# A change to a kernel

A Trainium2 kernel in Tile. Each change is traced through the code before it is run; then its result is given, and at the end why.

## The inputs

From the reference program:

~~~python
D_MODEL = 1024
BATCH = 1
SEQ = 256
DEPTH = 1
MEM_LEN = 256
MEM_HEADS = 4
MEM_HEAD_DIM = D_MODEL // MEM_HEADS
A_HEADS = 8
A_HEAD_DIM = 64
A_WIDTH = A_HEADS * A_HEAD_DIM
MOBA_BLOCK = 256
MOBA_TOPK = 3
B_HEADS = 4
B_QK_DIM = 64
B_V_DIM = 2 * B_QK_DIM
B_QK_WIDTH = B_HEADS * 2 * B_QK_DIM
B_WIDTH = B_HEADS * B_V_DIM
MIX_WIDTH = A_WIDTH + B_WIDTH
IN_WIDTH = 3 * A_WIDTH + 2 * B_QK_WIDTH + B_WIDTH
IN_SPLITS = [A_WIDTH, 2 * A_WIDTH, 3 * A_WIDTH, 3 * A_WIDTH + B_QK_WIDTH, 3 * A_WIDTH + 2 * B_QK_WIDTH]
N_ATT_HEADS = A_HEADS + B_HEADS
REL_BUCKETS = 32
REL_MAX_DIST = 128
D_FF = -(-8 * D_MODEL // (3 * 256)) * 256
Q_BLOCK = 128
EPS = 1e-6
NEG_INF = -1e30
DEPTH_2 = 2
HEAD_DIM = 64
ATTN_Q_HEADS = 8
ATTN_KV_HEADS = 2
ATTN_GROUP = ATTN_Q_HEADS // ATTN_KV_HEADS
WINDOW = 128
ATTN_BLOCK = 128
ROPE_THETA = 10000.0
ATTN_WIDTH = ATTN_Q_HEADS * HEAD_DIM
KV_WIDTH = ATTN_KV_HEADS * HEAD_DIM
CONV_WIDTH = D_MODEL // 2
SHORT_CONV_K = 3
GLA_HEADS = 4
def setup_inputs(seed=0):
    out = dict(first_inputs(seed))
    for name, value in second_inputs(seed + 1).items():
        if name != "x":
            out[name + "_2"] = value
    return out
def setup_inputs(seed=0):
    import zlib
    import numpy as np
    out = dict(_drawn_inputs(seed))
    spreads = {}
    factors = {'moba_out_g': 3.037,
     'diff_subln_g': 3.437,
     'cross_norm_g': 8.0,
     'mem_norm_g': 8.0,
     'ffn_norm_g': 3.022,
     'ffn_conv_b_2': 3.083,
     'ple_norm_2': 5.677,
     'hy_q_norm_2': 8.0,
     'hy_k_norm_2': 8.0,
     'gla_gate_bias_2': 2.961,
     'gla_o_norm_2': 3.019,
     'hy_sinks_2': 6.493}
    for name, (base, spread) in spreads.items():
        noise = np.random.default_rng([zlib.crc32(name.encode()), seed]).standard_normal(out[name].shape)
        drawn = base * np.exp(spread * noise) if base else spread * noise
        out[name] = __import__('jax').numpy.asarray(drawn.astype(out[name].dtype))
    for name, factor in factors.items():
        out[name] = (out[name] * factor).astype(out[name].dtype)
    return out
~~~

## The kernel

This version passes the check below. Parts that the changes do not touch are left out, as marked.

~~~python
import math
from contextlib import ExitStack
import numpy as np
import concourse.bass as bass
import concourse.tile as tile
from concourse import mybir
from concourse._compat import with_exitstack
F32 = mybir.dt.float32
F32R = mybir.dt.float32r
I32 = mybir.dt.int32
AF = mybir.ActivationFunctionType
ALU = mybir.AluOpType
AX = mybir.AxisListType
PSUM = bass.MemoryType.PSUM
DRAM = bass.MemoryType.DRAM
P = 128
D = 1024
S = 256
DFF = 2816
EPS = 1e-6
NEG = -1e30
LAMBDA_INIT = 0.8 - 0.6 * math.exp(-0.3 * 0)
MAGIC = 12582912.0
# ... lines 24 to 26 left out
LEVELS = (64, 32, 16, 8, 4, 2, 1)
# ... lines 28 to 30 left out
    tri = (t[None, :] >= t[:, None]).astype(np.float32) / 16.0
    win = np.where(np.concatenate([t[None, :] > t[:, None], t[None, :] <= t[:, None]], 1), 0.0, NEG).astype(np.float32)
    lvl = np.zeros((P, len(LEVELS), 64), np.int32)
# ... lines 34 to 48 left out
def body(ctx: ExitStack, tc: tile.TileContext, a, out):
    nc = tc.nc
    const = ctx.enter_context(tc.tile_pool(name="const", bufs=1))
    wp = ctx.enter_context(tc.tile_pool(name="wp", bufs=3))
    s4 = ctx.enter_context(tc.tile_pool(name="s4", bufs=22))
    t2 = ctx.enter_context(tc.tile_pool(name="t2", bufs=10))
    sm = ctx.enter_context(tc.tile_pool(name="sm", bufs=3))
    ps = ctx.enter_context(tc.tile_pool(name="ps", bufs=4, space=PSUM))
    pa = ctx.enter_context(tc.tile_pool(name="pa", bufs=3, space=PSUM))
    po = ctx.enter_context(tc.tile_pool(name="po", bufs=1, space=PSUM))
    dr = ctx.enter_context(tc.tile_pool(name="dr", bufs=1, space=DRAM))
    uid = [0]
    def nm(p):
        uid[0] += 1
        return f"{p}{uid[0]}"
    def T4(dt=F32):
        return s4.tile([P, 1024], dt, tag="s4", name=nm("a"))
    def T4k(dt=F32):
        return T4(dt).rearrange("p (k t) -> p k t", k=4)
    def T2(dt=F32):
        return t2.tile([P, 512], dt, tag="t2", name=nm("t"))
    def SM(n, tag):
        return sm.tile([P, n], F32, tag=tag, name=nm(tag))
    def BM():
        return ps.tile([P, 512], F32, tag="mm", name=nm("mm"))
    def BA():
        return pa.tile([P, 512], F32, tag="at", name=nm("at"))
    def BO():
        return po.tile([P, 512], F32, tag="ob", name=nm("ob"))
    def bc(ap, shape):
        return ap.to_broadcast(shape)
    small = nc.gpsimd.dma_start
    ident = const.tile([P, P], F32, name="ident")
    nc.sync.dma_start(ident, a["c_ident"])
    def vec(ap):
        return ap.rearrange("(k p) -> k p", p=P)
    def row_bcast(ap, n):
        return ap.rearrange("(o n) -> o n", o=1).to_broadcast([P, n])
    def columns(dst, aps, dma=small):
        raw, o = const.tile([P, P], F32, tag="rows", bufs=4, name=nm("rows")), 0
        for ap in aps:
            dma(raw[o:o + ap.shape[0], :], ap)
            o += ap.shape[0]
        def finish():
            b = BA()
            nc.tensor.transpose(b[:, :o], raw[:o, :], ident[:o, :o])
            nc.vector.tensor_copy(dst, b[:, :o])
        return finish
    gain = {}
    def gains(items, dma=small):
        tl = const.tile([P, sum(ap.shape[0] for _, ap in items)], F32, name=nm("gain"))
        o = 0
        for n, ap in items:
            gain[n] = tl[:, o:o + ap.shape[0]]
            o += ap.shape[0]
        return columns(tl, [ap for _, ap in items], dma)
    ones = const.tile([P, P], F32, name="ones")
    nc.gpsimd.memset(ones, 1.0)
    warm = const.tile([P, 1], F32, name="warm")
    def table(func):
        nc.scalar.activation(warm, ones[:, :1], func)
    table(AF.Sqrt)
    XT = const.tile([P, 8, S], F32, name="XT")
    xin = a["x"][0].rearrange("(t p) d -> p t d", p=P)
    xtok = [T4().rearrange("p (t d) -> p t d", t=2) for _ in range(2)]
    nc.sync.dma_start(xtok[0], xin[:, :, :512])
    gains([("mix", vec(a["mix_norm_g"][0]))], nc.sync.dma_start)()
    tri = const.tile([P, P], F32, name="tri")
    win = const.tile([P, S], F32, name="win")
    lvl = const.tile([P, len(LEVELS), 64], I32, name="lvl")
    gmoba = const.tile([P, 512], F32, name="gmoba")
    gsub = const.tile([P, P], F32, name="gsub")
    ggla = const.tile([P, 256], F32, name="ggla")
    gq = const.tile([P, 64], F32, name="gq")
    gk = const.tile([P, 64], F32, name="gk")
    FC = const.tile([P, 2, 4, 44], F32, name="FC")
    plan = []
    def plan_F(groups, k0s=(0, 4), nk=8):
        for k0 in k0s:
            for cols in groups:
                segs, o = [], 0
                for src, c0, wd in cols:
                    segs.append((src, k0, c0, wd, o))
                    o += wd
                plan.append((segs, min(4, nk - k0), o))
    def plan_T(src, c0, W, nk=8):
        plan_F([[(src, c0, W)]], range(0, nk, 4), nk)
    def plan_all():
        def one(src, c0):
            plan_F([[(src, c0, 512)]])
        def both(src, order=(0, 4)):
            plan_F([[(src, 0, 512)], [(src, 512, 512)]], order)
        def ffn(up, gate0, down):
            for j in range(0, DFF, 256):
                plan_F([[(gate0[0], gate0[1] + j, 256), (up[0], up[1] + j, 256)]])
            for half in range(2):
                plan_F([[(down, half * 512, 512)]], range(0, 22, 4), 22)
        src = a["w_in"][0]
# ... lines 147 to 156 left out
        src = a["hy_w_in_2"][0]
# ... lines 158 to 174 left out
    raws, parts = {}, {}
    loads, copies, splits = [0], [0, 0], [0, 0]
    def load(part=None):
        c = loads[0]
        if c == len(plan):
            return
        segs, nk, W = plan[c]
        if part in (None, 0):
            raws[c] = wp.tile([P, 4, 512], F32, tag="wr", name=nm("wr"))
        if part in (None, 3):
            loads[0] += 1
        for src, k0, c0, wd, o in segs:
            if part is not None:
                c0, wd, o = c0 + part * P, P, part * P
            nc.sync.dma_start(
                raws[c][:, :nk, o:o + wd],
                src[k0 * P:(k0 + nk) * P, c0:c0 + wd].rearrange("(k p) c -> p k c", p=P),
            )
    def split_first(f):
        if f == 0:
            parts[0] = tuple(wp.tile([P, 4, 512], F32R, tag=g, name=nm(g)) for g in ("wh", "wl"))
        split(*(z[:, :, f * P:(f + 1) * P] for z in (raws[0], *parts[0])))
        if f == 3:
            copies[0] = splits[0] = 1
            load()
    def step(at):
        c, k = at
        at[:] = [c, k + 1] if k + 1 < plan[c][1] else [c + 1, 0]
        return c, k, plan[c][2]
    def copy_next():
        if copies[0] < len(plan):
            c, k, W = step(copies)
            if k == 0:
                parts[c] = tuple(wp.tile([P, 4, 512], F32R, tag=g, name=nm(g)) for g in ("wh", "wl"))
            nc.scalar.copy(parts[c][0][:, k, :W], raws[c][:, k, :W])
    def split_next():
        if splits[0] < len(plan):
            if copies == splits:
                copy_next()
            c, k, W = step(splits)
            wh, wl = parts[c]
            nc.vector.tensor_sub(wl[:, k, :W], raws[c][:, k, :W], wh[:, k, :W])
            if splits[1] == 0:
                load()
    use = [0]
    def take():
        use[0] += 1
        return parts[use[0] - 1]
    lag = [0.0]
    def ease(n):
        lag[0] = min(lag[0] + n, 5)
    def ahead(q):
        i = use[0] - 1
        if i == 0:
            return
        cum = [sum(x[1] for x in plan[:c]) for c in (i + 2, i + 3)]
        goal = cum[0] + (q + 1) * (cum[1] - cum[0]) // 4 - max(4 - i, 0) - int(lag[0])
        lag[0] = max(lag[0] - 0.34, 0)
        while sum(x[1] for x in plan[:splits[0]]) + splits[1] < goal:
            split_next()
            if copies == splits and splits[1]:
                copy_next()
    def split(src, hi, lo):
        nc.scalar.copy(hi, src)
        nc.vector.tensor_sub(lo, src, hi)
    later = []
    def after(n, f):
        later.append([n, f])
    def quarter():
        for x in list(later):
            x[0] -= 1
            if x[0] <= 0:
                later.remove(x)
                x[1]()
    def flush():
        while later:
            quarter()
    side = []
    def tick():
        while side:
            try:
                next(side[0])
                return
            except StopIteration:
                side.pop(0)
    def drain():
        while side:
            tick()
    def group_F(h, groups=1, k0s=(0, 4), nk=8, done=None, late=0):
        banks = [[BM() for _ in range(2)] for _ in range(groups)]
        n, tot = [[0, 0] for _ in range(groups)], nk * 6
        for k0 in k0s:
            if groups > 1 and k0 != k0s[0]:
                drain()
            kn = min(4, nk - k0)
            for g in range(groups):
                wh, wl = take()
                for f in range(4):
                    ahead(f)
                    b = f // 2
                    dst = banks[g][b][:, (f % 2) * S:(f % 2) * S + S]
                    for k in range(kn):
                        hi, lo = h[k0 + k]
                        for w, x in ((wh, hi), (wh, lo), (wl, hi)):
                            nc.tensor.matmul(dst, w[:, k, f * P:(f + 1) * P], x, start=n[g][b] == 0, stop=n[g][b] == tot - 1)
                            n[g][b] += 1
                    quarter()
                    if f % 2 and done and k0 == k0s[-1]:
                        if late:
                            after(late, lambda i=2 * g + b, bank=banks[g][b]: done(i, bank))
                        else:
                            done(2 * g + b, banks[g][b])
                    tick()
        return banks
    def group_T(h, W, nk=8):
# ... lines 290 to 307 left out
    def new_h():
        hs = []
        for _ in range(2):
            hi, lo = T4k(F32R), T4k(F32R)
            hs += [(hi[:, k, :], lo[:, k, :]) for k in range(4)]
        return hs
    def transposes(src, kp):
        b = v3(BA(), 2)
        for j in range(2):
            for t in range(2):
                nc.tensor.transpose(b[:, j, t * P:(t + 1) * P], src[:, t, (kp * 2 + j) * P:(kp * 2 + j + 1) * P], ident)
        return b
    def trans_in(src, h, half, kp, gn):
        b, k0 = transposes(src, kp), half * 4 + kp * 2
        for j in range(2):
            nc.scalar.activation(h[k0 + j][0], b[:, j, :], AF.Copy, scale=gn[:, k0 + j:k0 + j + 1])
        for j in range(2):
            nc.vector.scalar_tensor_tensor(h[k0 + j][1], b[:, j, :], gn[:, k0 + j:k0 + j + 1], h[k0 + j][0], ALU.mult, ALU.subtract)
    def sumsq(src, ss, half):
        for t in range(2):
            junk = T2()
            nc.scalar.activation(junk, src[:, t, :], AF.Square, accum_out=ss[:, half * 2 + t:half * 2 + t + 1])
    def rsqrt_mean(ss, n, width, tag=None, r=None):
        v, q = SM(n, "v"), SM(n, "q")
        r = SM(n, tag) if r is None else r
        nc.vector.tensor_scalar(v, ss, 1.0 / width, EPS, ALU.mult, ALU.add)
        nc.scalar.activation(q, v, AF.Sqrt)
        nc.vector.reciprocal(r, q)
        nc.vector.tensor_mul(q, r, r)
        nc.vector.tensor_mul(q, q, v)
        nc.vector.tensor_scalar(q, q, -0.5, 1.5, ALU.mult, ALU.add)
        nc.vector.tensor_mul(r, r, q)
        return r
    def rstd_of(ss, tag):
        s = SM(2, "ssum")
        nc.vector.tensor_add(s, ss[:, 0:2], ss[:, 2:4])
        return rsqrt_mean(s, 2, D, tag)
    def row_tile(tag="rbc"):
        return sm.tile([P, S], F32, tag=tag, bufs=2, name=nm(tag))
    def row_scale(r, rb):
        b = BA()
        for t in range(2):
            dg = T2()
            nc.vector.tensor_scalar(dg[:, :P], ident, r[:, t:t + 1], None, ALU.mult)
            nc.tensor.matmul(b[:, t * P:(t + 1) * P], ones, dg[:, :P], start=True, stop=True)
        nc.vector.tensor_copy(rb, b[:, :S])
    def squares(scale=None):
        acc, end = T2(), []
        def square(i):
# ... lines 357 to 369 left out
        def total():
            b = BA()
            for t in range(2):
                for i, z in enumerate((acc[:, :S], end[0][:, :S], end[0][:, S:])):
                    nc.tensor.matmul(b[:, t:t + 1], z[:, t * P:(t + 1) * P], ones[:, :1], start=i == 0, stop=i == 2)
            return b[:, :2]
        return square, total
    def add_in(i, bank):
        xs = XT[:, 2 * i:2 * i + 2, :].rearrange("p k t -> p (k t)")
        nc.vector.tensor_add(xs, bank, xs)
    def split_x(h, i, g):
        for k in (2 * i, 2 * i + 1):
            hi, lo = h[k]
            nc.scalar.activation(hi, XT[:, k, :], AF.Copy, scale=g[:, k:k + 1])
            nc.vector.scalar_tensor_tensor(lo, XT[:, k, :], g[:, k:k + 1], hi, ALU.mult, ALU.subtract)
    def residual(h, nk, then, order=(0, 4)):
        def done(i, bank):
            ease(1 if nk == 8 else 2)
            add_in(i, bank)
            then(i)
            if i == 1:
                table(AF.Sqrt)
        if nk == 8:
            group_F(h, 2, order, nk, done=done)
        else:
            for half in range(2):
                group_F(h, 1, range(0, nk, 4), nk, done=lambda i, b: done(half * 2 + i, b))
    def norm_hook(g):
        h = new_h()
        square, total = squares()
        def hook(i):
            split_x(h, i, g)
            square(i)
        return h, total, hook
    def norm_rest(total, rows=True, at=(4, 7)):
        rs, rbc = SM(2, "rs"), row_tile() if rows else None
        after(at[0], lambda: rsqrt_mean(total(), 2, D, r=rs))
        if rows:
            after(at[1], lambda: row_scale(rs, rbc))
        return rs, rbc
    def v3(b, n):
        return b.rearrange("p (j t) -> p j t", j=n)
    def rb2(rb, n=2):
        return rb.unsqueeze(1).to_broadcast([P, n, S])
    h, ss = new_h(), SM(4, "ss")
    load(0)
    load(1)
    nc.sync.dma_start(xtok[1], xin[:, :, 512:])
    load(2)
    load(3)
    load()
    load()
    tab = const.tile([64, 12], F32, name="tab")
    nc.gpsimd.memset(tab[32:33], NEG)
    oneh, lamr = T2(), T2()
    small(tab[:32], a["rel_bias_table"])
    small(oneh[:33, :384], a["c_onehot"])
    small(lamr[:, :256], row_bcast(a["diff_lambda"][0].rearrange("a b -> (a b)"), 256))
    rs, rbc = SM(2, "rs"), row_tile()
    def x_in(i):
        b = transposes(xtok[i // 2], i % 2)
        nc.vector.tensor_copy(XT[:, 2 * i:2 * i + 2, :], b)
        split_x(h, i, gain["mix"])
    x_in(0)
    x_in(1)
    split_first(0)
    def start():
        for f in (1, 2, 3):
            split_first(f)
            if f > 1:
                x_in(f)
            yield
        for _ in range(4):
            split_next()
        for half in range(2):
            sumsq(xtok[half], ss, half)
        s = SM(2, "ssum")
        nc.vector.tensor_add(s, ss[:, 0:2], ss[:, 2:4])
        rsqrt_mean(s, 2, D, r=rs)
        yield
        yield
        yield
        row_scale(rs, rbc)
        yield
        bias_rows()
        yield
        more_gains()
        yield
        lambdas()
    side.append(start())
    bias = []
    def bias_rows():
        rb_ps = BA()
        nc.tensor.matmul(rb_ps[:12, :384], tab[:33, :], oneh[:33, :384], start=True, stop=True)
        rrow = T2()
        nc.vector.tensor_scalar(rrow[:12, :384], rb_ps[:12, :384], 8.0, None, ALU.mult)
        for g in range(3):
            skew = dr.tile([4, P, 384], F32, name=nm("skew"))
            small(skew, rrow[4 * g:4 * g + 4, :384].unsqueeze(1).to_broadcast([4, P, 384]))
            bias.append(T4k())
            small(bias[g], bass.AP(skew.tensor, skew.offset + 127, [[383, P], [P * 384, 4], [1, S]]))
    small(gmoba, row_bcast(a["moba_out_g"][0], 512))
    small(gsub, row_bcast(a["diff_subln_g"][0], P))
    more_gains = gains([("mem", vec(a["mem_norm_g"][0])), ("cross", vec(a["cross_norm_g"][0])), ("ffn", vec(a["ffn_norm_g"][0])),
           ("fin", vec(a["final_norm_g"]))]
          + [(f"{k}{i}", vec(a[f"{k}_norm_2"][i])) for i in range(2) for k in ("mix", "ffn", "ple")]
          + [("hyc", a["hy_conv_w_2"][0].rearrange("t (k p) -> (t k) p", p=P))])
    def scaled(dst, bank, rb, n, scale=None):
        if scale is None:
            nc.vector.tensor_mul(dst, v3(bank, n), rb2(rb, n))
        else:
            nc.vector.scalar_tensor_tensor(dst, v3(bank, n), scale, rb2(rb, n), ALU.mult, ALU.mult)
    def proj_F(h, rb, scale=None, late=0):
        o = T4k()
        group_F(h, done=lambda b, bank: scaled(o[:, 2 * b:2 * b + 2, :], bank, rb, 2, scale), late=late)
        return o
    def proj_T(h, W, r):
        banks = group_T(h, W)
        o = T4()[:, :2 * W].rearrange("p (t w) -> p t w", t=2)
        for t in range(2):
            nc.scalar.activation(o[:, t, :], banks[t][:, :W], AF.Copy, scale=r[:, t:t + 1])
        return o
    def half_rows(tl, hd):
        return tl[(hd % 2) * 64:(hd % 2) * 64 + 64, hd // 2, :]
    def scores(t, heads, qf, kf, bf, init, nmx, sums):
        n = S if t else P
        per = 512 // n
        heads = sorted(heads, key=lambda x: x % 2)
        outs = {}
        for h0 in range(0, len(heads), per):
            hs = heads[h0:h0 + per]
            b = BA()
            for j, hd in enumerate(hs):
                nc.tensor.matmul(b[:, j * n:(j + 1) * n], qf(hd)[:, t * P:(t + 1) * P], kf(hd)[:, :n],
                                 start=True, stop=True)
            lg = T2()
            for j, hd in enumerate(hs):
                nc.vector.tensor_tensor_reduce(
                    lg[:, j * n:(j + 1) * n], b[:, j * n:(j + 1) * n], bf(hd)[:, S - n:], -0.125,
                    init(hd), ALU.add, ALU.min, nmx[:, hd:hd + 1])
            for j, hd in enumerate(hs):
                nc.scalar.activation(lg[:, j * n:(j + 1) * n], lg[:, j * n:(j + 1) * n], AF.Exp, scale=-1.0,
                                     bias=nmx[:, hd:hd + 1], accum_out=sums[:, hd:hd + 1])
                outs[hd] = lg[:, j * n:(j + 1) * n]
        return outs
    def probs_T(t, probs):
        nb = 2 if t else 1
        per = 4 // nb
        heads, outs = list(probs), {}
        for h0 in range(0, len(heads), per):
            hs = heads[h0:h0 + per]
            b = BA()
            for j, hd in enumerate(hs):
                for s in range(nb):
                    c = (j * nb + s) * P
                    nc.tensor.transpose(b[:, c:c + P], probs[hd][:, s * P:(s + 1) * P], ident)
            pt, n = T2(), len(hs) * nb * P
            nc.scalar.copy(pt[:, :n], b[:, :n])
            for j, hd in enumerate(hs):
                outs[hd] = [pt[:, (j * nb + s) * P:(j * nb + s + 1) * P] for s in range(nb)]
        return outs
    def trans_out(src, hs, t):
        b = v3(BA(), 4)
        for k in range(4):
            nc.tensor.transpose(b[:, k, :], src[:, k * P:(k + 1) * P], ident)
        hi, lo = hs
        split(b, hi[:, :, t * P:(t + 1) * P], lo[:, :, t * P:(t + 1) * P])
    def attend(score, mid, vf, dv, post, dst):
        def pv(ob, pts):
            for hd, blocks in pts.items():
                for s, pt in enumerate(blocks):
                    nc.tensor.matmul(ob[:, hd * dv:(hd + 1) * dv], pt, vf(hd, s), start=s == 0, stop=s == len(blocks) - 1)
        st = [(SM(8, "nmx"), SM(8, "sums"), SM(8, "rc")) for _ in range(2)]
        lo, hi, al = range(4), range(4, 8), range(8)
        e0 = score(1, lo, st[1])
        yield
        yield
        e1 = score(1, hi, st[1])
        yield
        m0 = mid(1, lo, e0, st[1])
        yield
        p0 = probs_T(1, m0)
        yield
        m1 = mid(1, hi, e1, st[1])
        yield
        p1 = probs_T(1, m1)
        yield
        e2 = score(0, al, st[0])
        yield
        ob = BO()
        pv(ob, p0)
        yield
        m2 = mid(0, al, e2, st[0])
        pv(ob, p1)
        yield
        o1 = post(1, st[1], ob)
        yield
        p2 = probs_T(0, m2)
        yield
        yield
        trans_out(o1, dst, 1)
        ob = BO()
        pv(ob, p2)
        yield
        o0 = post(0, st[0], ob)
        yield
        yield
        yield
        trans_out(o0, dst, 0)
    def head_norm(o3, nh, width, extra, tag):
        s = SM(nh, tag + "s")
        for i in range(nh):
            junk = T2()
            nc.scalar.activation(junk[:, :width], o3[:, i, :], AF.Square, accum_out=s[:, i:i + 1])
        r = rsqrt_mean(s, nh, width, tag)
        if extra != 1.0:
            nc.vector.tensor_scalar(r, r, extra, None, ALU.mult)
        return r
    nlam = const.tile([P, 1], F32, name="nlam")
    def lambdas():
        lv = lamr[:, :256].rearrange("p (a b c) -> p a b c", a=2, b=2)
        lp = lamr[:, 256:384].rearrange("p (a c) -> p a c", a=2)
        nc.vector.tensor_mul(lp, lv[:, :, 0, :], lv[:, :, 1, :])
        lsum = SM(2, "lsum")
        nc.vector.tensor_reduce(lsum, lp, AX.X, ALU.add)
        nc.scalar.activation(lsum, lsum, AF.Exp)
        nc.vector.scalar_tensor_tensor(nlam, lsum[:, 1:2], -LAMBDA_INIT, lsum[:, 0:1], ALU.add, ALU.subtract)
    qa = proj_F(h, rbc, late=2)
    ka = proj_F(h, rbc)
    va = proj_T(h, 512, rs)
    drain()
    mixA = (T4k(F32R), T4k(F32R))
    def moba_post(t, st, ob):
        nmx, sums, rc = st
        nc.vector.reciprocal(rc, sums)
        o = T2()
        nc.vector.tensor_mul(o.rearrange("p (h d) -> p h d", h=8), v3(ob, 8), bc(rc.unsqueeze(2), [P, 8, 64]))
        junk, s1 = T2(), SM(1, "s1")
        nc.scalar.activation(junk, o, AF.Square, accum_out=s1)
        r1 = rsqrt_mean(s1, 1, 512, "r1")
        nc.vector.scalar_tensor_tensor(o, o, r1, gmoba, ALU.mult, ALU.mult)
        return o
# ... lines 612 to 617 left out
    for half in range(2):
# ... lines 619 to 621 left out
    hm, ssm, rsm, rbm = new_h(), SM(4, "ssm"), SM(2, "rsm"), row_tile("rbm")
    def memory():
        for half in range(2):
            for kp in range(2):
                trans_in(memt[half], hm, half, kp, gain["mem"])
                yield
            sumsq(memt[half], ssm, half)
        s = SM(2, "ssum")
        nc.vector.tensor_add(s, ssm[:, 0:2], ssm[:, 2:4])
        rsqrt_mean(s, 2, D, r=rsm)
        yield
        yield
        row_scale(rsm, rbm)
    side.append(memory())
    vb = proj_T(h, 512, rs)
    drain()
    mixB = (T4k(F32R), T4k(F32R))
    def diff_mid(t, hs, e, st):
        nmx, sums, rc = st
        a0, n = hs[0], len(hs)
        nc.vector.reciprocal(rc[:, a0:a0 + n], sums[:, a0:a0 + n])
        pd = {}
        for hd in range(a0 // 2, (a0 + n) // 2):
            m0, m1 = 2 * hd, 2 * hd + 1
            nc.vector.tensor_scalar(e[m1], e[m1], rc[:, m1:m1 + 1], nlam, ALU.mult, ALU.mult)
            nc.vector.scalar_tensor_tensor(e[m0], e[m0], rc[:, m0:m0 + 1], e[m1], ALU.mult, ALU.add)
            pd[hd] = e[m0]
        return pd
    def diff_post(t, st, ob):
        o3 = v3(ob, 4)
        r4 = head_norm(o3, 4, P, 1.0 - LAMBDA_INIT, "r4")
        o = T2()
        nc.vector.tensor_mul(v3(o, 4), o3, bc(r4.unsqueeze(2), [P, 4, P]))
        nc.vector.tensor_mul(v3(o, 4), v3(o, 4), bc(gsub.unsqueeze(1), [P, 4, P]))
        return o
    side.append(attend(
        lambda t, hs, st: scores(t, hs, lambda x: half_rows(qb, x), lambda x: half_rows(kb, x),
                                 lambda x: bias[2][:, x // 2, :], lambda x: 3e38, st[0], st[1]),
        diff_mid, lambda x, s: vb[:, s, x * P:(x + 1) * P], P, diff_post, mixB))
    KT = [proj_F(hm, rbm, late=0 if c else 2) for c in range(2)]
    V = [proj_T(hm, 512, rsm) for _ in range(2)]
    drain()
    mix = [(tl[0][:, k, :], tl[1][:, k, :]) for tl in (mixA, mixB) for k in range(4)]
    h, total, hook = norm_hook(gain["cross"])
    residual(mix, 8, hook)
    rs, rbc = norm_rest(total)
    oc = [(T4k(F32R), T4k(F32R)) for _ in range(2)]
    def cross(c, q):
        nmx, sums, rc = SM(4, "cn"), SM(4, "cs"), SM(4, "cr")
        def score(hd):
            sb = v3(BA(), 2)
            for t in range(2):
# ... lines 674 to 684 left out
        def norm(hd, pr):
            for t in range(2):
                i = 2 * hd + t
                nc.vector.tensor_scalar(pr[:, t * S:(t + 1) * S], pr[:, t * S:(t + 1) * S], rc[:, i:i + 1], None, ALU.mult)
        def pT(pr):
            b = BA()
            for s in range(2):
                for t in range(2):
                    nc.tensor.transpose(b[:, (s * 2 + t) * P:(s * 2 + t + 1) * P], pr[:, (t * 2 + s) * P:(t * 2 + s + 1) * P], ident)
            pt = T2()
            nc.scalar.copy(pt, b)
            return pt
        def pv(hd, pt):
            ob = v3(BA(), 2)
            for k in range(2):
                for s in range(2):
                    nc.tensor.matmul(ob[:, k, :], V[c][:, s, hd * S + k * P:hd * S + (k + 1) * P], pt[:, s * S:(s + 1) * S],
                                     start=s == 0, stop=s == 1)
            split(ob, oc[c][0][:, 2 * hd:2 * hd + 2, :], oc[c][1][:, 2 * hd:2 * hd + 2, :])
# ... lines 704 to 724 left out
    rs, rbc = norm_rest(total)
    def new_gu():
        tiles = [(T4k(F32R), T4k(F32R)) for _ in range(6)]
        return tiles, [(tiles[k // 4][0][:, k % 4, :], tiles[k // 4][1][:, k % 4, :]) for k in range(22)]
    def put_pair(p, tiles, j):
        hi, lo = tiles[j // 4]
        k = j % 4
        split(v3(p, 2), hi[:, k:k + 2, :], lo[:, k:k + 2, :])
    tiles, gu = new_gu()
    for j in range(0, 22, 2):
        g = T2()
        def glu(b, bank, j=j, g=g):
            if b == 0:
                scaled(v3(g, 2), bank, rbc, 2)
                nc.scalar.activation(g, g, AF.Silu)
            else:
                u = T2()
                scaled(v3(u, 2), bank, rbc, 2)
                nc.vector.tensor_mul(u, u, g)
                put_pair(u, tiles, j)
        group_F(h, done=glu, late=0 if j else 2)
    small(win, a["c_win"])
    pos_i = const.tile([P, 2], I32, name="pos_i")
    small(pos_i, a["positions_2"][0].rearrange("(t p) -> p t", p=P))
    freq = const.tile([P, 32], F32, name="freq")
# ... lines 750 to 752 left out
    sink = const.tile([P, 8], F32, name="sink")
    small(sink, row_bcast(a["hy_sinks_2"][0], 8))
    pos = const.tile([P, 2], F32, name="pos")
    nsink = const.tile([P, 8], F32, name="nsink")
    halfpi = const.tile([P, 1], F32, name="halfpi")
    nc.gpsimd.memset(halfpi, math.pi / 2)
    cosn = const.tile([P, 2, 32], F32, name="cosn")
    sinn = const.tile([P, 2, 32], F32, name="sinn")
# ... lines 761 to 784 left out
        nc.scalar.activation(cosn, ang, AF.Sin, scale=-1.0, bias=halfpi)
    side.append(tables())
    gcomb = const.tile([P, 8], F32, name="gcomb")
# ... lines 788 to 790 left out
    def hook_both(i):
        hook(i)
        square(i)
    residual(gu, 22, hook_both)
    rt, rbc = SM(2, "rt"), row_tile()
    def norm_twice():
        rs, rs2, rq, rbf = SM(2, "rs"), SM(2, "rs2"), SM(2, "rq"), row_tile("rbm")
        def stats():
            rsqrt_mean(total(), 2, D, r=rs)
            b = total2()
            nc.vector.tensor_mul(rq, rs, rs)
            nc.vector.tensor_mul(rq, rq, b)
            rsqrt_mean(rq, 2, D, r=rs2)
            nc.vector.tensor_mul(rt, rs, rs2)
        def scale(k):
            nc.vector.scalar_tensor_tensor(XT[:, k, :], XT[:, k, :], gain["fin"][:, k:k + 1], rbf, ALU.mult, ALU.mult)
        after(4, stats)
# ... lines 808 to 821 left out
    qT = T4k()
    kT = T2().rearrange("p (k t) -> p k t", k=2)
    def rotate():
        rots = []
        for t in range(2):
# ... lines 827 to 835 left out
            yield
            nc.vector.tensor_mul(q3[:, :8], q3[:, :8], bc(gq.unsqueeze(1), [P, 8, 64]))
            nc.vector.tensor_mul(q3[:, 8:], q3[:, 8:], bc(gk.unsqueeze(1), [P, 2, 64]))
            r3 = rot.rearrange("p (h d) -> p h d", h=10)
            cb_, sb_ = bc(cosn[:, t:t + 1, :], [P, 10, 32]), bc(sinn[:, t:t + 1, :], [P, 10, 32])
            x1, x2 = q3[:, :, :32], q3[:, :, 32:]
            for u, (p, q, op) in enumerate(((x1, x2, ALU.subtract), (x2, x1, ALU.add))):
                yield
                tmp = T2()[:, :320].rearrange("p (h d) -> p h d", h=10)
# ... lines 845 to 849 left out
            for u in range(2):
                nc.vector.tensor_copy(kd[:, :, u, :], r3[:, 8:10, :])
            rots.append((rot, kd))
            yield
        for t in range(2):
            rot, kd = rots[t]
            b = v3(BA(), 4)
            for k in range(4):
                nc.tensor.transpose(b[:, k, :], rot[:, k * P:(k + 1) * P], ident)
            nc.vector.tensor_copy(qT[:, :, t * P:(t + 1) * P], b)
            b = BA()[:, :S].rearrange("p (k t) -> p k t", k=2)
            for k in range(2):
                nc.tensor.transpose(b[:, k, :], kd[:, k].rearrange("p u d -> p (u d)"), ident)
            nc.vector.tensor_copy(kT[:, :, t * P:(t + 1) * P], b)
            yield
    def swa_post(t, st, ob):
        nmx, sums, rc = st
        es = SM(8, "es")
        nc.vector.tensor_add(es, sink, nmx)
        nc.scalar.activation(es, es, AF.Exp)
        nc.vector.tensor_add(es, es, sums)
        nc.vector.reciprocal(rc, es)
        o = T2()
        nc.vector.tensor_mul(o.rearrange("p (h d) -> p h d", h=8), v3(ob, 8), bc(rc.unsqueeze(2), [P, 8, 64]))
        return o
    mixA = (T4k(F32R), T4k(F32R))
    mixB = (T4k(F32R), T4k(F32R))
    side.append(rotate())
    side.append(attend(
        lambda t, hs, st: scores(t, hs, lambda x: half_rows(qT, x),
                                 lambda x: kT[(x % 2) * 64:(x % 2) * 64 + 64, x // 4, :],
                                 lambda x: win, lambda x: nsink[:, x:x + 1], st[0], st[1]),
        lambda t, hs, e, st: {x: e[x] for x in hs},
        lambda x, s: vs[:, s, (x // 4) * 64:(x // 4) * 64 + 64], 64, swa_post, mixA))
    pt0 = T2().rearrange("p (t d) -> p t d", t=2)
    small(pt0, a["p_2"][0, 0].rearrange("(t p) d -> p t d", p=P))
    cc = proj_F(h, rbc)
    cx = proj_F(h, rbc)
    nc.vector.tensor_mul(cc, cc, cx)
    cy = cx
    for k in range(4):
        wc = [gain["hyc"][:, 4 * i + k:4 * i + k + 1] for i in range(3)]
        nc.scalar.activation(cy[:, k, :], cc[:, k, :], AF.Copy, scale=wc[2])
        nc.vector.scalar_tensor_tensor(cy[:, k, 1:], cc[:, k, :S - 1], wc[1], cy[:, k, 1:], ALU.mult, ALU.add)
        nc.vector.scalar_tensor_tensor(cy[:, k, 2:], cc[:, k, :S - 2], wc[0], cy[:, k, 2:], ALU.mult, ALU.add)
    nc.vector.tensor_mul(cy, cy, rb2(rbc, 4))
    def conv_out(b, bank):
        c2 = cy[:, 2 * b:2 * b + 2, :]
        nc.vector.tensor_mul(c2, v3(bank, 2), c2)
        split(c2, mixB[0][:, 2 * b:2 * b + 2, :], mixB[1][:, 2 * b:2 * b + 2, :])
    group_F(h, done=conv_out)
    mix = [(tl[0][:, k, :], tl[1][:, k, :]) for tl in (mixA, mixB) for k in range(4)]
    def ple_prep(pt):
        hi, lo = T2(F32R).rearrange("p (k t) -> p k t", k=2), T2(F32R).rearrange("p (k t) -> p k t", k=2)
        b = v3(BA(), 2)
        for k in range(2):
            for t in range(2):
                nc.tensor.transpose(b[:, k, t * P:(t + 1) * P], pt[:, t, k * P:(k + 1) * P], ident)
        split(b, hi, lo)
        return [(hi[:, k, :], lo[:, k, :]) for k in range(2)]
    def ple_proj(i, h):
        pp = [T4(), T4()]
        for c in range(2):
            banks = group_F(h, 1, (0,), 2)[0] if i == 0 else group_T(h, 512, 2)
            for t in range(2):
                nc.scalar.copy(pp[c][:, t * 512:(t + 1) * 512] if i == 0 else pp[t][:, c * 512:(c + 1) * 512], banks[t])
        return pp
    def conv_ffn(i, mixh, pt, order, nxt_gain):
        ph = ple_prep(pt)
        g = gain[f"ffn{i}"]
        h, total, hook = norm_hook(g)
        residual(mixh, 8, hook, order)
        drain()
        flush()
        rs, rbc = norm_rest(total, at=(8, 11))
        pp = ple_proj(i, ph)
        hn = []
        def normed(k):
            if k % 4 == 0:
                hn.append((T4k(F32R), T4k(F32R)))
            xn = T2()
            for j in range(2):
                nc.vector.scalar_tensor_tensor(xn[:, j * S:(j + 1) * S], XT[:, k + j, :], g[:, k + j:k + j + 1],
                                               rbc, ALU.mult, ALU.mult)
            split(v3(xn, 2), *(tl[:, k % 4:k % 4 + 2, :] for tl in hn[k // 4]))
        for k in range(0, 8, 2):
            after(4 + k // 2, lambda k=k: normed(k))
        tiles, gu = new_gu()
        for j in range(0, 22, 2):
            cv = [T2(), T2()]
            if j == 2:
                h = [(hi[:, k, :], lo[:, k, :]) for hi, lo in hn for k in range(4)]
            def conv(b, bank, j=j, cv=cv):
                if j == 0:
                    zs = T2()
                    scaled(v3(zs, 2), bank, rbc, 2)
                    bank = zs
                for q in range(2):
                    f = j + q + 22 * b
                    sl = slice(q * S, (q + 1) * S)
                    nc.scalar.activation(cv[b][:, sl], bank[:, sl], AF.Identity, scale=FC[:, i, 2, f:f + 1], bias=FC[:, i, 3, f:f + 1])
                for q in range(2):
                    f = j + q + 22 * b
                    z, y = bank[:, q * S:(q + 1) * S], cv[b][:, q * S:(q + 1) * S]
                    nc.vector.scalar_tensor_tensor(y[:, 1:], z[:, :S - 1], FC[:, i, 1, f:f + 1], y[:, 1:], ALU.mult, ALU.add)
                    nc.vector.scalar_tensor_tensor(y[:, 2:], z[:, :S - 2], FC[:, i, 0, f:f + 1], y[:, 2:], ALU.mult, ALU.add)
                if b == 0:
                    after(1, lambda: nc.scalar.activation(cv[0], cv[0], AF.Gelu))
                else:
                    nc.vector.tensor_mul(cv[1], cv[1], cv[0])
                    after(1, lambda: put_pair(cv[1], tiles, j))
            group_F(h, done=conv, late=0 if j else 2)
        flush()
        h, total, hook = norm_hook(gain[f"ple{i}"])
        residual(gu, 22, hook)
        rs, rbc = norm_rest(total, nxt_gain is not None)
        if nxt_gain is not None:
            h2, total2, hook2 = norm_hook(nxt_gain)
            def done(b, bank):
                g = T2()
                scaled(v3(g, 2), bank, rbc, 2)
                nc.scalar.activation(g, g, AF.Sigmoid)
                nc.vector.tensor_mul(g, g, pp[b // 2][:, (b % 2) * 512:(b % 2) * 512 + 512])
                add_in(b, g)
                hook2(b)
            for c in range(2):
                group_F(h, done=lambda b, bank, c=c: done(2 * c + b, bank), late=0 if c else 2)
            return h2, total2
        xo = [T4(), T4()]
        def back():
            for t in range(2):
                for c in range(2):
                    b = v3(BA(), 4)
                    for k in range(4):
                        nc.tensor.transpose(b[:, k, :], XT[:, c * 4 + k, t * P:(t + 1) * P], ident)
                    nc.scalar.copy(v3(xo[t][:, c * 512:(c + 1) * 512], 4), b)
                    yield
        side.append(back())
        for c0, W in ((0, 512), (512, 256), (768, 256)):
            banks = group_T(h, W)
            drain()
            for t in range(2):
                g = T2()[:, :W]
                xs = xo[t][:, c0:c0 + W]
                nc.scalar.activation(g, banks[t][:, :W], AF.Sigmoid, scale=rs[:, t:t + 1])
                nc.vector.tensor_mul(g, g, pp[t][:, c0:c0 + W])
                nc.vector.tensor_add(xs, xs, g)
                nc.sync.dma_start(out[0, t * P:(t + 1) * P, c0:c0 + W], xs)
    h, total = conv_ffn(0, mix, pt0, (4, 0), gain["mix1"])
    rs, rbc = norm_rest(total)
    small(tri, a["c_tri"])
    small(ggla, row_bcast(a["gla_o_norm_2"][0], 256))
    small(lvl, a["c_lvl"])
    gub = T2()
    small(gub[:16, :], a["gla_w_gate_up_2"][0])
    small(gub[16:17, :], a["gla_gate_bias_2"])
    gw = a["gla_w_in_2"][0]
    glr = T2()[:, :S]
    nc.gpsimd.memset(glr[:32], 1.0)
    def thin(dt=F32):
        return T2(dt)[:, :128].rearrange("p (k c) -> p k c", k=8)
    graw, gwh, gwl = thin(), thin(F32R), thin(F32R)
    small(graw, gw[:, 2048:2064].rearrange("(k p) c -> p k c", p=P))
    split(graw, gwh, gwl)
    b = BA()
    for k in range(8):
        hi, lo = h[k]
        for i, (w, x) in enumerate(((gwh, hi), (gwh, lo), (gwl, hi))):
            nc.tensor.matmul(b[:16, :S], w[:, k, :], x, start=k == 0 and i == 0, stop=k == 7 and i == 2)
    after(7, lambda: nc.vector.tensor_mul(glr[:16], b[:16, :S], rbc[:16]))
    gT = T4k()
    def decays():
        la, zs = [], []
        for t in range(2):
            z = BA()
            nc.tensor.matmul(z, glr[:17, t * P:(t + 1) * P], gub[:17, :], start=True, stop=True)
            e = T2()
            nc.scalar.activation(e, z, AF.Abs)
            nc.scalar.activation(e, e, AF.Exp, scale=-1.0)
            zs.append((z, e))
        yield
        for z, e in zs:
            w1 = T2()
            nc.vector.tensor_scalar(w1, e, 1.0, None, ALU.add)
            nc.vector.scalar_tensor_tensor(w1, w1, -1.0, e, ALU.add, ALU.subtract)
            nc.vector.scalar_tensor_tensor(w1, z, 0.0, w1, ALU.min, ALU.add)
            nc.scalar.activation(e, e, AF.Ln, bias=1.0)
# ... lines 1037 to 1052 left out
    def halves(tl, w):
        v = tl.rearrange("p k t -> p (k t)").rearrange("p (n u w) -> p n u w", u=2, w=w)
        return v[:, :, 0, :], v[:, :, 1, :]
    def second(ap, w):
        return ap.rearrange("p h (n u w) -> p h n u w", u=2, w=w)[:, :, :, 1, :]
    def level(w):
        E = T4k()
# ... lines 1060 to 1062 left out
        mid = bc(g0[:, :, w - 1:w], [P, n, w])
# ... lines 1064 to 1073 left out
    def gram(w, E):
        for t in range(2) if w < 128 else (None,):
            b = v3(BA(), 4)
            for hd in range(4):
                z = (E[:, hd, :P], E[:, hd, P:]) if t is None else (E[:, hd, t * P:(t + 1) * P],) * 2
                nc.tensor.matmul(b[:, hd, :], z[0], z[1], start=True, stop=True)
            if t is None:
                nc.scalar.copy(v3(Sx, 4), b)
                continue
            m = lvl[:, LEVELS.index(w), :].rearrange("p (n w) -> p n w", w=w)
            nc.vector.copy_predicated(second(v3(St[t], 4), w), m.unsqueeze(1).to_broadcast([P, 4, 64 // w, w]), second(b, w))
# ... lines 1085 to 1106 left out
    mixB = (T4k(F32R), T4k(F32R))
# ... lines 1108 to 1139 left out
    mix = [(tl[0][:, k, :], tl[1][:, k, :]) for tl in (mixA, mixB) for k in range(4)]
    conv_ffn(1, mix, pt1, (0, 4), None)
    last = {}
    for ins in list(nc.cur_bb.bb.instructions):
        if ins.engine in last:
            tc.add_manual_dep(ins, last[ins.engine], mybir.DependencyInfo(mybir.DependencyClass.NoSync, mybir.DependencyReason.DATA),
                              reason="trace order")
        last[ins.engine] = ins.name
_INS = [
# ... lines 1149 to 1155 left out
def kernel(**inputs):
# ... lines 1157 to 1162 left out
    for name, arr in host.items():
        arrays[f"in_{name}_dram"] = arr
        aps[name] = nc.dram_tensor(f"in_{name}_dram", arr.shape, mybir.dt.from_np(arr.dtype), kind="ExternalInput").ap()
    out = nc.dram_tensor("out_0_dram", (1, S, D), F32, kind="ExternalOutput").ap()
# ... lines 1167 to 1171 left out
~~~

## The check

Each version is built for the chip and then run in the instruction-level simulator with its race detector on. The run must end, and the outputs must be finite and agree with the reference within bounds. A version can fail by a data race, a semaphore race, a deadlock, NaN or inf, wrong values, a read of memory that it has not written, or a refusal by the build. The simulator fills memory that was never written with NaN and refuses most reads of bytes that still belong to an earlier tile. Tile gives a tile its slot at its first write; tiles of one tag take their slots in the order in which the code first writes them, while other ready work may be reordered; a deadlock over slots is found when the kernel is built.

## Change 1, to the kernel above

~~~diff
--- before.py
+++ after.py
@@ -117,7 +117,6 @@
     win = const.tile([P, S], F32, name="win")
     lvl = const.tile([P, len(LEVELS), 64], I32, name="lvl")
     gmoba = const.tile([P, 512], F32, name="gmoba")
-    gsub = const.tile([P, P], F32, name="gsub")
     ggla = const.tile([P, 256], F32, name="ggla")
     gq = const.tile([P, 64], F32, name="gq")
     gk = const.tile([P, 64], F32, name="gk")
@@ -199,23 +198,22 @@
             load()
     def step(at):
         c, k = at
-        at[:] = [c, k + 1] if k + 1 < plan[c][1] else [c + 1, 0]
-        return c, k, plan[c][2]
+        at[:] = [c, k + 2] if k + 2 < plan[c][1] else [c + 1, 0]
+        return c, slice(k, k + 2), plan[c][2]
     def copy_next():
         if copies[0] < len(plan):
-            c, k, W = step(copies)
-            if k == 0:
+            c, ks, W = step(copies)
+            if ks.start == 0:
                 parts[c] = tuple(wp.tile([P, 4, 512], F32R, tag=g, name=nm(g)) for g in ("wh", "wl"))
-            nc.scalar.copy(parts[c][0][:, k, :W], raws[c][:, k, :W])
+            nc.scalar.copy(parts[c][0][:, ks, :W], raws[c][:, ks, :W])
     def split_next():
-        if splits[0] < len(plan):
-            if copies == splits:
-                copy_next()
-            c, k, W = step(splits)
-            wh, wl = parts[c]
-            nc.vector.tensor_sub(wl[:, k, :W], raws[c][:, k, :W], wh[:, k, :W])
-            if splits[1] == 0:
-                load()
+        if copies == splits:
+            copy_next()
+        c, ks, W = step(splits)
+        wh, wl = parts[c]
+        nc.vector.tensor_sub(wl[:, ks, :W], raws[c][:, ks, :W], wh[:, ks, :W])
+        if splits[1] == 0:
+            load()
     use = [0]
     def take():
         use[0] += 1
@@ -230,7 +228,7 @@
         cum = [sum(x[1] for x in plan[:c]) for c in (i + 2, i + 3)]
         goal = cum[0] + (q + 1) * (cum[1] - cum[0]) // 4 - max(4 - i, 0) - int(lag[0])
         lag[0] = max(lag[0] - 0.34, 0)
-        while sum(x[1] for x in plan[:splits[0]]) + splits[1] < goal:
+        while splits[0] < len(plan) and sum(x[1] for x in plan[:splits[0]]) + splits[1] + 1 < goal:
             split_next()
             if copies == splits and splits[1]:
                 copy_next()
@@ -427,22 +425,28 @@
     small(lamr[:, :256], row_bcast(a["diff_lambda"][0].rearrange("a b -> (a b)"), 256))
     rs, rbc = SM(2, "rs"), row_tile()
     def x_in(i):
-        b = transposes(xtok[i // 2], i % 2)
-        nc.vector.tensor_copy(XT[:, 2 * i:2 * i + 2, :], b)
-        split_x(h, i, gain["mix"])
+        nc.vector.tensor_copy(XT[:, 2 * i:2 * i + 2, :], transposes(xtok[i // 2], i % 2))
     x_in(0)
     x_in(1)
     split_first(0)
+    split_x(h, 0, gain["mix"])
+    split_x(h, 1, gain["mix"])
     def start():
-        for f in (1, 2, 3):
-            split_first(f)
-            if f > 1:
-                x_in(f)
-            yield
-        for _ in range(4):
-            split_next()
-        for half in range(2):
-            sumsq(xtok[half], ss, half)
+        split_first(1)
+        yield
+        split_first(2)
+        x_in(2)
+        sumsq(xtok[0], ss, 0)
+        split_x(h, 2, gain["mix"])
+        yield
+        split_first(3)
+        x_in(3)
+        split_x(h, 3, gain["mix"])
+        yield
+        split_next()
+        sumsq(xtok[1], ss, 1)
+        split_next()
+        yield
         s = SM(2, "ssum")
         nc.vector.tensor_add(s, ss[:, 0:2], ss[:, 2:4])
         rsqrt_mean(s, 2, D, r=rs)
@@ -469,8 +473,7 @@
             bias.append(T4k())
             small(bias[g], bass.AP(skew.tensor, skew.offset + 127, [[383, P], [P * 384, 4], [1, S]]))
     small(gmoba, row_bcast(a["moba_out_g"][0], 512))
-    small(gsub, row_bcast(a["diff_subln_g"][0], P))
-    more_gains = gains([("mem", vec(a["mem_norm_g"][0])), ("cross", vec(a["cross_norm_g"][0])), ("ffn", vec(a["ffn_norm_g"][0])),
+    more_gains = gains([("sub", vec(a["diff_subln_g"][0])), ("mem", vec(a["mem_norm_g"][0])), ("cross", vec(a["cross_norm_g"][0])), ("ffn", vec(a["ffn_norm_g"][0])),
            ("fin", vec(a["final_norm_g"]))]
           + [(f"{k}{i}", vec(a[f"{k}_norm_2"][i])) for i in range(2) for k in ("mix", "ffn", "ple")]
           + [("hyc", a["hy_conv_w_2"][0].rearrange("t (k p) -> (t k) p", p=P))])
@@ -528,13 +531,17 @@
             for j, hd in enumerate(hs):
                 outs[hd] = [pt[:, (j * nb + s) * P:(j * nb + s + 1) * P] for s in range(nb)]
         return outs
-    def trans_out(src, hs, t):
+    def trans_out(src, hs, t, g=None):
         b = v3(BA(), 4)
         for k in range(4):
             nc.tensor.transpose(b[:, k, :], src[:, k * P:(k + 1) * P], ident)
-        hi, lo = hs
-        split(b, hi[:, :, t * P:(t + 1) * P], lo[:, :, t * P:(t + 1) * P])
-    def attend(score, mid, vf, dv, post, dst):
+        hi, lo = (z[:, :, t * P:(t + 1) * P] for z in hs)
+        if g is None:
+            split(b, hi, lo)
+        else:
+            nc.scalar.activation(hi, b, AF.Copy, scale=g)
+            nc.vector.scalar_tensor_tensor(lo, b, g, hi, ALU.mult, ALU.subtract)
+    def attend(score, mid, vf, dv, post, dst, g=None):
         def pv(ob, pts):
             for hd, blocks in pts.items():
                 for s, pt in enumerate(blocks):
@@ -567,7 +574,7 @@
         p2 = probs_T(0, m2)
         yield
         yield
-        trans_out(o1, dst, 1)
+        trans_out(o1, dst, 1, g)
         ob = BO()
         pv(ob, p2)
         yield
@@ -575,7 +582,7 @@
         yield
         yield
         yield
-        trans_out(o0, dst, 0)
+        trans_out(o0, dst, 0, g)
     def head_norm(o3, nh, width, extra, tag):
         s = SM(nh, tag + "s")
         for i in range(nh):
@@ -652,12 +659,11 @@
         r4 = head_norm(o3, 4, P, 1.0 - LAMBDA_INIT, "r4")
         o = T2()
         nc.vector.tensor_mul(v3(o, 4), o3, bc(r4.unsqueeze(2), [P, 4, P]))
-        nc.vector.tensor_mul(v3(o, 4), v3(o, 4), bc(gsub.unsqueeze(1), [P, 4, P]))
         return o
     side.append(attend(
         lambda t, hs, st: scores(t, hs, lambda x: half_rows(qb, x), lambda x: half_rows(kb, x),
                                  lambda x: bias[2][:, x // 2, :], lambda x: 3e38, st[0], st[1]),
-        diff_mid, lambda x, s: vb[:, s, x * P:(x + 1) * P], P, diff_post, mixB))
+        diff_mid, lambda x, s: vb[:, s, x * P:(x + 1) * P], P, diff_post, mixB, gain["sub"]))
     KT = [proj_F(hm, rbm, late=0 if c else 2) for c in range(2)]
     V = [proj_T(hm, 512, rsm) for _ in range(2)]
     drain()
@@ -856,11 +862,11 @@
             b = v3(BA(), 4)
             for k in range(4):
                 nc.tensor.transpose(b[:, k, :], rot[:, k * P:(k + 1) * P], ident)
-            nc.vector.tensor_copy(qT[:, :, t * P:(t + 1) * P], b)
+            nc.scalar.copy(qT[:, :, t * P:(t + 1) * P], b)
             b = BA()[:, :S].rearrange("p (k t) -> p k t", k=2)
             for k in range(2):
                 nc.tensor.transpose(b[:, k, :], kd[:, k].rearrange("p u d -> p (u d)"), ident)
-            nc.vector.tensor_copy(kT[:, :, t * P:(t + 1) * P], b)
+            nc.scalar.copy(kT[:, :, t * P:(t + 1) * P], b)
             yield
     def swa_post(t, st, ob):
         nmx, sums, rc = st
@@ -883,10 +889,14 @@
         lambda x, s: vs[:, s, (x // 4) * 64:(x // 4) * 64 + 64], 64, swa_post, mixA))
     pt0 = T2().rearrange("p (t d) -> p t d", t=2)
     small(pt0, a["p_2"][0, 0].rearrange("(t p) d -> p t d", p=P))
-    cc = proj_F(h, rbc)
-    cx = proj_F(h, rbc)
-    nc.vector.tensor_mul(cc, cc, cx)
-    cy = cx
+    rbc2 = row_tile("rbm")
+    nc.vector.tensor_mul(rbc2, rbc, rbc)
+    cc = proj_F(h, rbc2)
+    def conv_in(b, bank):
+        c2 = cc[:, 2 * b:2 * b + 2, :]
+        nc.vector.tensor_mul(c2, v3(bank, 2), c2)
+    group_F(h, done=conv_in)
+    cy = T4k()
     for k in range(4):
         wc = [gain["hyc"][:, 4 * i + k:4 * i + k + 1] for i in range(3)]
         nc.scalar.activation(cy[:, k, :], cc[:, k, :], AF.Copy, scale=wc[2])
@@ -914,6 +924,17 @@
             for t in range(2):
                 nc.scalar.copy(pp[c][:, t * 512:(t + 1) * 512] if i == 0 else pp[t][:, c * 512:(c + 1) * 512], banks[t])
         return pp
+    small(tri, a["c_tri"])
+    small(ggla, row_bcast(a["gla_o_norm_2"][0], 256))
+    small(lvl, a["c_lvl"])
+    def thin(dt=F32):
+        return T2(dt)[:, :128].rearrange("p (k c) -> p k c", k=8)
+    gw = a["gla_w_in_2"][0]
+    thins = []
+    def gate_weights():
+        thins.extend((thin(), thin(F32R), thin(F32R)))
+        small(thins[0], gw[:, 2048:2064].rearrange("(k p) c -> p k c", p=P))
+        after(4, lambda: split(*thins))
     def conv_ffn(i, mixh, pt, order, nxt_gain):
         ph = ple_prep(pt)
         g = gain[f"ffn{i}"]
@@ -933,14 +954,14 @@
                                                rbc, ALU.mult, ALU.mult)
             split(v3(xn, 2), *(tl[:, k % 4:k % 4 + 2, :] for tl in hn[k // 4]))
         for k in range(0, 8, 2):
-            after(4 + k // 2, lambda k=k: normed(k))
+            after(6 + k, lambda k=k: normed(k))
         tiles, gu = new_gu()
         for j in range(0, 22, 2):
             cv = [T2(), T2()]
-            if j == 2:
+            if j == 4:
                 h = [(hi[:, k, :], lo[:, k, :]) for hi, lo in hn for k in range(4)]
             def conv(b, bank, j=j, cv=cv):
-                if j == 0:
+                if j < 4:
                     zs = T2()
                     scaled(v3(zs, 2), bank, rbc, 2)
                     bank = zs
@@ -964,6 +985,7 @@
         residual(gu, 22, hook)
         rs, rbc = norm_rest(total, nxt_gain is not None)
         if nxt_gain is not None:
+            gate_weights()
             h2, total2, hook2 = norm_hook(nxt_gain)
             def done(b, bank):
                 g = T2()
@@ -997,24 +1019,15 @@
                 nc.sync.dma_start(out[0, t * P:(t + 1) * P, c0:c0 + W], xs)
     h, total = conv_ffn(0, mix, pt0, (4, 0), gain["mix1"])
     rs, rbc = norm_rest(total)
-    small(tri, a["c_tri"])
-    small(ggla, row_bcast(a["gla_o_norm_2"][0], 256))
-    small(lvl, a["c_lvl"])
     gub = T2()
     small(gub[:16, :], a["gla_w_gate_up_2"][0])
     small(gub[16:17, :], a["gla_gate_bias_2"])
-    gw = a["gla_w_in_2"][0]
     glr = T2()[:, :S]
     nc.gpsimd.memset(glr[:32], 1.0)
-    def thin(dt=F32):
-        return T2(dt)[:, :128].rearrange("p (k c) -> p k c", k=8)
-    graw, gwh, gwl = thin(), thin(F32R), thin(F32R)
-    small(graw, gw[:, 2048:2064].rearrange("(k p) c -> p k c", p=P))
-    split(graw, gwh, gwl)
     b = BA()
     for k in range(8):
         hi, lo = h[k]
-        for i, (w, x) in enumerate(((gwh, hi), (gwh, lo), (gwl, hi))):
+        for i, (w, x) in enumerate(((thins[1], hi), (thins[1], lo), (thins[2], hi))):
             nc.tensor.matmul(b[:16, :S], w[:, k, :], x, start=k == 0 and i == 0, stop=k == 7 and i == 2)
     after(7, lambda: nc.vector.tensor_mul(glr[:16], b[:16, :S], rbc[:16]))
     gT = T4k()
~~~

### Trace

1. The diff, in order.
- `gsub` leaves the `const` pool.
- `step` moves by 2 k-rows. `copy_next` and `split_next` handle slices of `parts[c]` and `raws[c]` (tags `wr`, `wh`, `wl`, 3 slots each). The guard moves from `split_next` into the `while` of `ahead`.
- `x_in` loses `split_x`, and `start()` is rewritten with a different series of yields (tiles `h`, `XT`, `ss`, `rs`, `rbc`).
- `gain["sub"]` joins `more_gains`. `trans_out` and `attend` take `g`, and `diff_post` loses a multiply.
- `rotate` copies `qT` and `kT` on the scalar engine.
- The conv input uses `rbc2` (tag `rbm`), `conv_in` and a new `cy`.
- The small loads and `thins` move earlier. `normed` runs at `6 + k`, and the switch of `h` is at `j == 4`.

2. Step width. The printed plan calls give `min(4, nk - k0)` with nk 8 or 22: chunks of 4, and a last chunk of 2 for k0 = 20. `ple_proj` consumes nk = 2. `plan_all` is partly left out. For a chunk of 4, `step` gives `slice(0,2)` and then `slice(2,4)`, and moves to `[c+1, 0]`. For a chunk of 2, one step suffices. No printed chunk is odd. The slices `[:, ks, :W]` are three-dimensional on both sides, so the operand shapes agree.

3. Can `ahead` run too far or fall short? At i = 1, q = 0, with four-row chunks, `cum[0]` is 12 and goal is 12 + 1 - 3 = 10. The position is 8, 9 < 10, so one split reaches 10. At q = 3, goal is 13. The position reaches 12 and 13 < 13 stops it; chunk 2 is complete for the next `take`. Position stays even and never passes goal, and goal is at most the sum before chunk i+3. So `parts[i+3]` is not allocated before chunk i's matmuls are traced. At the end, `splits[0] < len(plan)` stops the loop before `plan[c]` would overflow. This part holds.

4. Operands before the first matmuls. `x_in(0)`, `x_in(1)`, `split_first(0)`, `split_x(h, 0, ...)` and `split_x(h, 1, ...)` write h[0] to h[3] and the first 128 weight columns. The k0 = 0 chunk reads exactly h[0..3]. Its f = 0 turn reads columns 0:128. Later quarters of `parts[0]` come from ticks 1, 2 and 3, each before the turn that reads them. h[4..5] come in tick 2 and h[6..7] in tick 3, ahead of the k0 = 4 chunk. Chunk 1 is split in tick 4 by two `split_next()` calls of two rows each, four rows in all. Every operand of the matmuls is written.

5. Where do `rs` and `rbc` get written now? `tick()` runs once at the end of each f turn, and `start()` is the only generator in `side`. In the passing version the yields fall thus:
- ticks 1 to 3: the loop over f
- tick 4: splits, both `sumsq`, `rsqrt_mean`
- ticks 5 and 6: nothing
- tick 7: `row_scale(rs, rbc)`

In the new version:
- tick 1: `split_first(1)`
- tick 2: `split_first(2)`, `x_in(2)`, `sumsq(xtok[0], ss, 0)`, `split_x`
- tick 3: `split_first(3)`, `x_in(3)`, `split_x`
- tick 4: `split_next`, `sumsq(xtok[1], ss, 1)`, `split_next`, then the added `yield`
- tick 5: `tensor_add(s, ...)`, `rsqrt_mean(s, 2, D, r=rs)`, then the first of the three unchanged yields
- ticks 6 and 7: the second and third of them
- tick 8: `row_scale(rs, rbc)`

The write of `rbc` is therefore one tick later. Question: does its first reader still come after it?

6. The first reader is in `qa = proj_F(h, rbc, late=2)`. Its `done` is `scaled(...)`, which reads `rb2(rb, n)`. In `group_F` the turn order is `ahead(f)`, matmuls, `quarter()`, then possibly `after(late, ...)`, then `tick()`. The k0 = 0 chunk uses ticks 1 to 4 and registers nothing, since `k0 == k0s[-1]` is false. The k0 = 4 chunk goes as follows:
- f = 0: `quarter()` has nothing, tick 5.
- f = 1: `quarter()` has nothing, then `after(2, ...)` for bank 0, tick 6.
- f = 2: `quarter()` lowers the count to 1, tick 7.
- f = 3: `quarter()` lowers the count to 0 and calls `done(0, bank)`; tick 8 comes only afterwards.

In the old order tick 7 had already traced `nc.vector.tensor_copy(rb, b[:, :S])`. In the new order `nc.vector.tensor_mul(dst, v3(bank, n), rb2(rb, n))` is traced before any instruction writes `rbc`. `rbc` comes from `row_tile()` and nothing else touches it before that point. Dependencies follow trace order, so the later write becomes something that waits for the read, never a producer. The tile has no slot or data at this read.

7. Could something else run the generator sooner? `drain()` in `group_F` needs `groups > 1`, and here groups is 1. `ahead` calls only `split_next` and `copy_next`. The explicit `drain()` stands after `va`. Nothing printed closes the gap.

8. The `sub` gain. Row counts are 1 + 8·4 + 48 + 12 = 93, within 128 partitions. `gain["sub"]` is [P, 1]. After the transpose in `trans_out` the partition is the index inside a 128-wide head, so one gain per partition matches all four heads. `more_gains()` is traced in tick 10, long before `attend` uses it. ScalarE and VectorE reading the PSUM bank `b` into SBUF is allowed. This is sound.

9. Conv input. `proj_F(h, rbc2)` gives c·rbc², and `conv_in` multiplies by the raw bank, which equals the former product of two scaled terms. `rbc2` is written by `tensor_mul(rbc2, rbc, rbc)` before use. `cy` is a fresh tile: the activation writes `cy[:, k, :]` before the shifted adds. The moved scalar copies only change engine.

10. FFN normalisation and thin weights. `norm_rest(at=(8, 11))` precedes the `ple_proj` turns. `normed` moves to counts 6, 8, 10 and 12. `row_scale` has count 11, so it must be compared with them. For i = 0, `ple_proj` makes two groups of four turns, and its eight quarters come before the `after(6 + k, ...)` calls. By then `row_scale` has 3 left against 6 for the first `normed`, so it comes first. Groups j = 0 and 2 make 16 turns, so all four are done before j = 4 reads `hn`. `j < 4` scales the groups that still use unnormalised h. `thins` are split after four turns, before the gate matmuls. `group_T` is left out, so its turns for i = 1 are not counted here.

11. Weighing. The read of `rbc` in the first `done` of `qa` is fixed by the tick count and happens on every schedule, at the very start of the kernel. No other fault was found. The forecast is a read of a tile that has never been written.

Verdict before the run: it reads memory that it has not written, or goes out of bounds (chance of passing: 3 in 100).

### Result

The version read memory that it had not written, or went out of bounds.

~~~text
RuntimeError: Attempt to read data for sbuf tensor rbc17_128 (id: 34) accessed memory that's uninitialized
~~~

## Trying a fix

Steps 5 and 6 found this fault: the tile that the message calls `rbc17_128` is the first `rbc`, read by `done(0, bank)` before tick 8 writes it. The repair can return `row_scale` to tick 7; dropping one later `yield` keeps the new split of the squares.

~~~diff
--- before.py
+++ after.py
@@ -453,5 +453,4 @@
         yield
         yield
-        yield
         row_scale(rs, rbc)
         yield
~~~

With two yields left after `rsqrt_mean`, tick 5 writes `rs` and tick 7 writes `rbc`, before the f = 3 `quarter()` calls `done(0, bank)`. `bias_rows`, `more_gains` and `lambdas` return to ticks 8, 9 and 10. No tile is added. The risk is a hidden second fault: `rbc2` now reads a later `rbc` at once, and that tile's write rests partly on left-out lines. A pass is likely. Chance of passing: 84 in 100.

The patched version passed the check.

The run confirms that `rbc` is written before its first read and that this version meets the check, which answers the doubt about `rbc2`; it was not run on a chip. The patch cures the fault and keeps the split of the squares. It gives up one turn between `rsqrt_mean` and `row_scale`. By the count, `late=3` for `qa` would also put the read after the write, in `ka`'s first turn.

## Why change 1 failed

The deciding rule comes from the code together with Tile's tracking: dependencies follow the order in which instructions are traced, so a later write cannot feed an earlier read. Before the change, the tick that closed one turn wrote the scale just ahead of the next turn's `quarter()`, with no turn to spare.

A chip would be harmed too. VectorE's queue is strict FIFO, and there the multiply stands before the copy, so bank 0 of `qa` would be scaled by whatever bytes SBUF held (not run).

The trace in hindsight. The forecast was right, and by the real cause. Steps 5 and 6 decided it, and step 7 correctly rules out an earlier drain.

Recounted and holding: 93 gain rows, goals 10 and 13 in step 3, counts 6, 8, 10 and 12 against the 3 left in step 10.

The patched version settles that the other changes it keeps, among them the two-row steps, `gain["sub"]`, `conv_in` and the moved `thins`, together meet the check; none was run alone. Step 3 computed its goals only with `lag` at 0. Steps 2 and 10 touch left-out lines (`plan_all`, `group_T`) and said so.

To carry over. When yields are added or moved, or work is moved between them, in a generator that is advanced once per turn, count the tick of each write in it and compare it with the turn of the first reader, delayed or not, including whether that reader runs before or after the tick within its turn.
